# A change to a kernel

A Trainium2 kernel in raw Bass. Each change is traced through the code before it is run; then its result is given, and at the end why.

## The inputs

From the reference program:

~~~python
D_MODEL = 1024
BATCH = 1
SEQ = 1024
DEPTH = 1
DEC_BATCH = 8
DEC_SEQ = 1
PAST_LEN = 8192
PAGE_SIZE = 128
MIX_WIDTH = D_MODEL
SB_WIDTH = MIX_WIDTH // 2
SSM_WIDTH = MIX_WIDTH - SB_WIDTH
SB_HEAD_DIM = 64
SB_HEADS = SB_WIDTH // SB_HEAD_DIM
SB_BIAS_INIT = -8.0
SSM_GROUP = 16
SSM_GROUPS = SSM_WIDTH // SSM_GROUP
SSM_STATE = 64
D_FF = 2816
N_MEM = 256
X_HEADS = 4
X_HEAD_DIM = D_MODEL // X_HEADS
Q_BLOCK = 128
EPS = 1e-6
DT_MIN = 0.001
DT_MAX = 0.1
A_RE_CLIP = -1e-4
kernel_name = 'hymba_stickbreak_s5_macaron_step'
F32 = jnp.float32
~~~

The reference program's inputs, by name, type and shape:

~~~text
x_prompt: float32 [1, 1024, 1024]
x_sample: float32 [8, 1, 1024]
cache_k: float32 [1, 640, 128, 8, 64]
cache_v: float32 [1, 640, 128, 8, 64]
state_ssm_re: float32 [1, 8, 32, 64]
state_ssm_im: float32 [1, 8, 32, 64]
cache_mem_k: float32 [1, 8, 256, 4, 256]
cache_mem_v: float32 [1, 8, 256, 4, 256]
page_table: int32 [8, 64]
mem_prompt: float32 [1, 256, 1024]
g_ffn1: float32 [1, 1024]
w_ffn1_gate: float32 [1, 1024, 2816]
w_ffn1_up: float32 [1, 1024, 2816]
w_ffn1_down: float32 [1, 2816, 1024]
g_mix: float32 [1, 1024]
w_in: float32 [1, 1024, 2048]
sb_bias: float32 [1, 8]
ssm_a_re: float32 [1, 32, 64]
ssm_a_im: float32 [1, 32, 64]
ssm_log_dt: float32 [1, 32]
ssm_b_re: float32 [1, 32, 64, 16]
ssm_b_im: float32 [1, 32, 64, 16]
ssm_c_re: float32 [1, 32, 16, 64]
ssm_c_im: float32 [1, 32, 16, 64]
ssm_d: float32 [1, 512]
w_glu: float32 [1, 512, 512]
b_glu: float32 [1, 512]
g_sb_out: float32 [1, 512]
g_ssm_out: float32 [1, 512]
w_out: float32 [1, 1024, 1024]
g_xattn: float32 [1, 1024]
g_mem: float32 [1, 1024]
w_xq: float32 [1, 1024, 1024]
w_xk: float32 [1, 1024, 1024]
w_xv: float32 [1, 1024, 1024]
w_xo: float32 [1, 1024, 1024]
g_ffn2: float32 [1, 1024]
w_ffn2_gate: float32 [1, 1024, 2816]
w_ffn2_up: float32 [1, 1024, 2816]
w_ffn2_down: float32 [1, 2816, 1024]
g_final: float32 [1024]
~~~

## The kernel

This version passes the check below. Parts that the changes do not touch are left out, as marked.

~~~python
import math
from contextlib import ExitStack
import concourse.bass as bass
from concourse import mybir
from concourse.alu_op_type import AluOpType as ALU
F32 = mybir.dt.float32
F32R = mybir.dt.float32r
I32 = mybir.dt.int32
ACT = mybir.ActivationFunctionType
AX = mybir.AxisListType
ds = bass.ds
P = 128
EPS = 1e-6
KD = 8
NP = 1024
NS = 8
NT = NP + NS
# ... lines 18 to 22 left out
ALL_TILES = [(0, 344), (344, 344), (688, 344)]
# ... lines 24 to 40 left out
    def load(self, eng, n, c, src, shape=None):
# ... lines 42 to 53 left out
    def hi(self, act, n, c, turn, free=None, used=None):
        s = self.slot(n, c)
        act.wait_ge(self.landed[s], 16 * (n // self.ring + 1 if isinstance(n, int) else turn))
        if free is not None:
            act.wait_ge(free, used)
        act.activation(self.k.whi[c % W_RING][:, 0:self.width], self.slots[s][:, 0:self.width], ACT.Copy).then_inc(self.hi_done, 1)
    def lo(self, dve, n, c):
        dve.wait_ge(self.hi_done, n + 1)
        dve.tensor_tensor(self.k.wlo[c % W_RING][:, 0:self.width], self.slots[self.slot(n, c)][:, 0:self.width],
                          self.k.whi[c % W_RING][:, 0:self.width].bitcast(F32), ALU.subtract).then_inc(self.lo_done, 1)
# ... lines 64 to 81 left out
    def __init__(self, k, name, tiles, src, gain, hi, lo, square=None, acc=None, root=None, mean=None, banks=(), blocks=KD,
                 first=1):
# ... lines 84 to 93 left out
    def hi(self, act, m):
        t, k, t0, n = self.at(m)
        act.activation(self.hi_[:, k, t0:t0 + n], self.src(k, t0, n), ACT.Copy, scale=self.gain(k)).then_inc(self.hi_done, 1)
    def lo(self, v, m):
        t, k, t0, n = self.at(m)
        v.wait_ge(self.hi_done, m + 1)
        v.scalar_tensor_tensor(out=self.lo_[:, k, t0:t0 + n], in0=self.src(k, t0, n), scalar=self.gain(k),
                               in1=self.hi_[:, k, t0:t0 + n].bitcast(F32), op0=ALU.mult, op1=ALU.subtract).then_inc(self.lo_done, 1)
# ... lines 102 to 104 left out
        t0, n = self.tiles[t]
# ... lines 106 to 121 left out
    def sums(self, pe, t):
        n = self.tiles[t][1]
        pe.wait_ge(self.added, (t + 1) * (self.blocks - 1))
        if t >= len(self.banks):
            pe.wait_ge(self.averaged, t - len(self.banks) + 1)
        pe.matmul(self.k.ps[self.banks[t % len(self.banks)]][:, 0:n], self.k.ones[:, :], self.acc[:, t, 0:n],
                  start=True, stop=True).then_inc(self.summed, 1)
    def roots(self, act, t):
        t0, n = self.tiles[t]
        act.wait_ge(self.summed, t + 1)
        act.activation(self.mean_[:, t, 0:n], self.k.ps[self.banks[t % len(self.banks)]][:, 0:n], ACT.Copy, scale=1.0 / (self.blocks * P),
                       bias=EPS).then_inc(self.averaged, 1)
        act.wait_ge(self.averaged, t + 1)
        act.activation(self.root[:, t0:t0 + n], self.mean_[:, t, 0:n], ACT.Abs_reciprocal_sqrt).then_inc(self.rooted, 1)
    def invert(self, v, t):
        t0, n = self.tiles[t]
# ... lines 138 to 146 left out
        t0, n = self.tiles[t]
# ... lines 148 to 156 left out
        self.flat = acc[:, :, :].rearrange("p t n -> p (t n)")
        self.scaled = k.place("y_T", [P, KD, NT], 0)
        self.rows = k.place("y_rows", [P, 9, D], 32.25)
        self.mean, self.root, self.step = (k.at(f"y_{n}", [P, 9]) for n in ("mean", "root", "step"))
# ... lines 161 to 167 left out
        t0, n = self.tiles[t]
# ... lines 169 to 174 left out
        t0, n = self.tiles[t]
# ... lines 176 to 186 left out
    def sums(self, pe, g):
        b, m, p = self.GROUPS[g]
        pe.wait_ge(self.added, self.TILES_BEFORE[g] * (KD - 1))
        if 0 < g < 3:
            pe.wait_ge(self.averaged, g)
        for j in range(b, b + m):
            i = pe.matmul(self.k.ps[self.SUM_BANK[g]][0:p, j:j + 1], self.flat[:, j * P:j * P + p], self.k.ones[:, 0:1], start=True, stop=True)
        i.then_inc(self.summed, 1)
    def roots(self, act, g):
        b, m, p = self.GROUPS[g]
        act.wait_ge(self.summed, g + 1)
        act.activation(self.mean[0:p, b:b + m], self.k.ps[self.SUM_BANK[g]][0:p, b:b + m], ACT.Copy, scale=1.0 / D, bias=EPS).then_inc(self.averaged, 1)
        act.wait_ge(self.averaged, g + 1)
        act.activation(self.root[0:p, b:b + m], self.mean[0:p, b:b + m], ACT.Abs_reciprocal_sqrt).then_inc(self.rooted, 1)
# ... lines 201 to 213 left out
        for half in range(2):
# ... lines 215 to 265 left out
    def __init__(self, k, name, count, src, hi, lo, tiles, banks, blocks=KD, late=None, more=(), operand=None):
# ... lines 267 to 272 left out
    def bank(self, c, t):
        return self.banks[(c * len(self.tiles) + t) % len(self.banks)]
# ... lines 275 to 280 left out
    def sp(self, sp):
        self.units(sp, lambda n, c, turn: self.w.load(sp, n, c, self.src(n, c, turn - 1), self.blocks))
# ... lines 283 to 287 left out
        T = len(self.tiles)
        def hi(n, c, turn):
            self.w.hi(act, n, c, turn, self.summed, n * T + T)
# ... lines 291 to 304 left out
        at = (0, 6, 12) if self.late.count() > 15 else (0, 3, 6)
        return at.index(m) if m in at else None
# ... lines 307 to 335 left out
        T = len(self.tiles)
# ... lines 337 to 351 left out
        T = len(self.tiles)
# ... lines 353 to 386 left out
        b, at = divmod(t, self.PERIOD)
# ... lines 388 to 396 left out
        b, at = divmod(t - self.VALUES - (self.PERIOD - 1), self.PERIOD)
# ... lines 398 to 406 left out
class Decode:
# ... lines 408 to 410 left out
    VR = 8
# ... lines 412 to 438 left out
        self.sums = k.sem(f"{name}_sums")
# ... lines 440 to 443 left out
        self.v_used = k.sem(f"{name}_v_used")
# ... lines 445 to 516 left out
        last = 8 * (self.PAGES - 1)
# ... lines 518 to 528 left out
    def own_heads(self, v, b):
        v.wait_ge(self.v_used, (b + 1) * 16)
        v.wait_ge(self.logw, 2 * min(b + 2, Timetable.SCORED_HERE))
        if b == 0:
            v.wait_ge(self.consts, 11)
        v.tensor_tensor(self.own[:, :], self.k.ps[6][:, :], self.mask[:, :], ALU.mult).then_inc(self.own_done, 1)
# ... lines 535 to 555 left out
    def store(self, act, b):
        act.wait_ge(self.columns_done, b + 1)
        act.activation(self.k.osT[:, :, b:b + 1], self.k.ps[6][:, 0:4].rearrange("p (k a) -> p k a", a=1),
                       ACT.Copy).then_inc(self.stored, 1)
# ... lines 560 to 570 left out
        b, quad = divmod(n, 16)
# ... lines 572 to 581 left out
    def columns(self, pe, b):
        pe.wait_ge(self.own_done, b + 1)
        for j in range(4):
            i = pe.matmul(self.k.ps[6][:, j:j + 1], self.own[:, j * P:(j + 1) * P], self.k.ones[:, 0:1],
                          start=True, stop=True)
        i.then_inc(self.columns_done, 1)
# ... lines 588 to 596 left out
        at = lambda name, shape, kb: k.nc.alloc_sbuf_tensor_at(name, shape, F32, offset=k.x_offset + kb * 1024)
# ... lines 598 to 632 left out
class LastWeights:
    PAGES = 64
    BANK = 7
    def __init__(self, k, z):
        at = lambda name, shape, kb: k.nc.alloc_sbuf_tensor_at(name, shape, F32, offset=k.x_offset + int(kb * 1024))
# ... lines 638 to 669 left out
        self.sums, self.later, self.within, self.logw = (self.k.sem(f"lastw_{s}") for s in ("sums", "later", "within", "logw"))
# ... lines 671 to 673 left out
        last = 8 * (self.PAGES - 1)
        bank = self.k.ps[self.BANK]
# ... lines 676 to 690 left out
class Values:
    VR = 16
    FIRST = Timetable.WEIGHED_HERE
    COUNT = NS - FIRST
# ... lines 695 to 698 left out
        self.pages_in, self.weights_in, self.consts, self.v_used, self.own_done, self.columns_done, self.stored, self.exped = (
            k.sem(f"late_v_{s}") for s in ("pages_in", "weights_in", "consts", "used", "own_done", "columns", "stored", "exped"))
# ... lines 701 to 703 left out
    def load_weights(self, sp):
        sp.wait_ge(self.k.weights_kept, 16)
        sp.dma_start(self.w[0][:, :], self.k.ws_dram[0]).then_inc(self.weights_in, 16)
    def last_weights(self, act):
        act.activation(self.w[1][:, :], self.w[1][:, :], ACT.Exp).then_inc(self.exped, 1)
    FIRST_PAGES = range(VR)
    OTHERS = range(VR, COUNT * 64)
# ... lines 711 to 722 left out
    def load(self, eng, parity, pages):
        for n in pages[parity::2]:
            if n >= self.VR:
                eng.wait_ge(self.v_used, n // 4 - self.VR // 4 + 1)
            page = eng.value_load(self.pages[0:1, n:n + 1], min_val=0, max_val=639)
            eng.dma_start(self.vt[:, n % self.VR], self.values[:, ds(page, 1), :]).then_inc(self.v_in[n % self.VR], 16)
    def weigh(self, pe, n):
        b, quad = divmod(n, 16)
# ... lines 731 to 740 left out
    def own_heads(self, v, b):
        v.wait_ge(self.consts, 9)
        v.wait_ge(self.v_used, (b + 1) * 16)
        v.tensor_tensor(self.own[:, b], self.k.ps[self.BANKS[b]], self.mask[:, :], ALU.mult).then_inc(self.own_done, 1)
    def columns(self, pe, b):
        pe.wait_ge(self.own_done, b + 1)
        for j in range(4):
            i = pe.matmul(self.k.ps[self.BANKS[b]][:, j:j + 1], self.own[:, b, j * P:(j + 1) * P], self.k.ones[:, 0:1],
                          start=True, stop=True)
        i.then_inc(self.columns_done, 1)
    def store(self, act, b):
        act.wait_ge(self.columns_done, b + 1)
        act.activation(self.k.osT[:, :, self.FIRST + b:self.FIRST + b + 1],
                       self.k.ps[self.BANKS[b]][:, 0:4].rearrange("p (k a) -> p k a", a=1), ACT.Copy).then_inc(self.stored, 1)
class Kernel:
# ... lines 756 to 760 left out
    def sem(self, name):
        return self.nc.alloc_semaphore(name=name)
    def at(self, name, shape, dt=F32):
# ... lines 764 to 769 left out
    def persistent(self):
# ... lines 771 to 783 left out
        self.psum = self.ctx.enter_context(nc.psum_tensor("banks", [P, 8 * 512], F32))
        self.ps = [self.psum[:, b * 512:(b + 1) * 512] for b in range(8)]
        self.arena = self.cursor
        self.ssm_angle, self.ssm_ck, self.ssm_gt, self.ssm_rot, self.ssm_states = 13, 60, 66, 210, 28
# ... lines 788 to 790 left out
        self.rot_dram = [scratch(f"rot{i}_scratch", [P, 2048]) for i in range(2)]
# ... lines 792 to 802 left out
        columns = lambda name: self.a[name].rearrange("(k p) n -> p k n", p=P)
# ... lines 804 to 815 left out
    def samples_ahead(self):
        nc, a, o, ps, place = self.nc, self.a, self.o, self.ps, self.place
        CH, RING, NFF, FB = 256, 5, FF // 256, FF // P
        T, L, C, G = 16, 8, 16, 32
# ... lines 820 to 824 left out
        scaled = place("a_scaled", [P, 2, 512], 104)
        ac = place("a_ac", [P, 4, 512], 120)
        gT = place("a_gT", [P, FB, 32], 128)
# ... lines 828 to 842 left out
        ck = [place(f"a_ck{i}", [P, T, L + 1, C], 9 * i) for i in range(2)]
# ... lines 844 to 849 left out
        rot = [place(f"a_rot{i}", [P, T, P], 8 * i, ring=True) for i in range(2)]
        half = [place(f"a_half{i}", [P, T * P // 2], 16 + 4 * i, ring=True) for i in range(2)]
# ... lines 852 to 855 left out
        m8 = smalls[:, 288:304]
        s0 = smalls[:, 304:560]
# ... lines 858 to 880 left out
        at = {item: n for n, item in enumerate(order)}
        bank_of = lambda item: ps[5 + at[item] % 2]
        groups_of = lambda i: slice(i // 2 * 8 + i % 2, i // 2 * 8 + 8, 2)
# ... lines 884 to 894 left out
        with nc.Block() as block:
# ... lines 896 to 966 left out
                def take(item, *moves):
                    act.wait_ge(q["turned"], at[item] + 1)
                    for out, in_ in moves:
                        ins = act.activation(out, in_, ACT.Copy)
                    ins.then_inc(q["taken"], 1)
# ... lines 972 to 1023 left out
                def hi(m):
                    t, k = divmod(m, KD)
                    act.wait_ge(q["p_scaled"], m + 1)
                    if m == 0:
                        act.wait_ge(q["stored_ck"], 32)
                        act.wait_ge(q["stored_kernels"], 48)
                    act.activation(self.hhi[:, k, t * 512:(t + 1) * 512], scaled[:, m % 2], ACT.Copy).then_inc(q["p_hi"], 1)
# ... lines 1031 to 1050 left out
            def _(v):
                n_v = [0]
                def step(ins):
                    n_v[0] += 1
                    ins.then_inc(q["v"], 1)
                    v.wait_ge(q["v"], n_v[0])
                def tt(out, x, y, op):
                    step(v.tensor_tensor(out, x, y, op))
# ... lines 1059 to 1121 left out
                def outputs():
                    v.wait_ge(q["taken"], at["c", 1] + 1)
                    cmul(ck[0][:, :, :, :], ck[1][:, :, :, :], by_step(pw[:, 0], L + 1), by_step(pw[:, 1], L + 1),
                         by_state(craw[0], L + 1), by_state(craw[1], L + 1), full(tmp[0], L + 1), full(tmp[1], L + 1), minus_im=True)
                    assert n_v[0] == self.ssm_ck, n_v[0]
# ... lines 1127 to 1240 left out
            def _(pe):
                mm = pe.matmul
# ... lines 1243 to 1247 left out
                def sums(j):
                    pe.wait_ge(q["squared"], j + 1)
                    for k in range(KD):
                        i = mm(SUMS, self.ones[:, :], sq[:, k * NS:(k + 1) * NS], start=k == 0, stop=k == KD - 1)
                    i.then_inc(q["sums"], 1)
# ... lines 1253 to 1282 left out
                for c in range(NFF):
# ... lines 1284 to 1303 left out
                    for i_ in KERNELS(c):
# ... lines 1305 to 1307 left out
                        for m in range(4):
                            t_, e = i_ // 2 * 4 + m, i_ % 2
# ... lines 1310 to 1363 left out
    def ffn1(self):
# ... lines 1365 to 1367 left out
        T, N, GROUPS, DOWNS, DR = 2, NP, FF // 256, 2 * KD, 2
# ... lines 1369 to 1371 left out
        ghi = self.at(f"{name}_ghi", [P, 2, N], F32R)
        glo = self.at(f"{name}_glo", [P, 2, N], F32R)
        sg = self.at(f"{name}_silu", [P, T, 512])
        gt = self.at(f"{name}_g", [P, T, 512])
        GATE, UP = (0, 1), (2, 3)
# ... lines 1377 to 1395 left out
        def weight_unit(n):
            kind, i, f = units[n]
# ... lines 1398 to 1404 left out
        def freed(n):
            kind, i, f = units[n - 3]
# ... lines 1407 to 1410 left out
        with nc.Block() as block:
            @block.sync
            def _(sp):
                def load(n):
                    if n < len(units):
                        src, parts = weight_unit(n)
                        w.load(sp, n, n % 6, src, parts)
# ... lines 1418 to 1441 left out
            def _(act):
# ... lines 1443 to 1445 left out
                def hi(n):
                    w.hi(act, n, n % 6, n // 2 + 1, *(freed(n) if n >= 3 else (None, None)))
# ... lines 1448 to 1547 left out
            def _(pe):
                pe.sem_inc(down_ps, 1)
                def unit_tile(kind, i, f, t):
# ... lines 1551 to 1555 left out
                    bank = (UP if is_up else GATE)[t]
# ... lines 1557 to 1612 left out
    def seven_operands(self, name):
        H, KH = NT // 2, KD // 2
        block = KH * H * 4 / 1024
        where = {"b11": (4, 5), "t2": (6, 7), "t3": (0, 1), "t4": (2, 12), "b21": (3, 8), "t1": (9, 13), "b22": (10, 11)}
        hi = [self.place(f"{name}_{x}_hi", [P, KH, H], block * h, F32R) for x, (h, _) in where.items()]
        lo = [self.place(f"{name}_{x}_lo", [P, KH, H], block * l, F32R) for x, (_, l) in where.items()]
        sums = {x: self.place(f"{name}_{x}", [P, KH, H], block * (16 if x == "t3" else l)) for x, (_, l) in where.items()}
        return hi, lo, [sums[x] for x in where], self.place(f"{name}_acc", [P, 3, 344], 14 * block)
    def seven_ahead(self, proj, gain):
        tiles = ALL_TILES
        H, KH = NT // 2, KD // 2
        B11, T2, T3, T4, _, T1, _ = range(7)
        hi, lo, total, acc = self.seven = self.seven_operands("ffn2")
# ... lines 1626 to 1678 left out
    def ffn_by_seven(self, name, gate, up, down, gain):
        a, ps = self.a, self.ps
        tiles = ALL_TILES
        T, N = len(tiles), NT
        GROUPS = FF // 256
        TILES_DOWN = KD * T
        H, S, KH = NT // 2, NT // 4, KD // 2
# ... lines 1686 to 1690 left out
        ghi = self.at(f"{name}_ghi", [P, 2, N], F32R)
        glo = self.at(f"{name}_glo", [P, 2, N], F32R)
# ... lines 1693 to 1703 left out
        final = Final(self, tiles, y_acc, y_square)
# ... lines 1705 to 1710 left out
        X, Y, Z = (self.psum[:, b * 512:(b + 2) * 512].rearrange("p (a n) -> p a n", a=2)[:, :, 0:S] for b in (0, 2, 4))
        SLOT = [[X, Y, Z, Y, X, Z, Y], [X, Z, Y, Z, X, Y, Z]]
        cols = lambda x, half: x[:, half * H:(half + 1) * H].rearrange("p (a n) -> p a n", a=2)
# ... lines 1714 to 1734 left out
        with self.nc.Block() as block:
# ... lines 1736 to 1749 left out
            def _(act):
                def split(i, ph, o):
# ... lines 1752 to 1847 left out
            def _(v):
                def low(i, ph, o):
                    n = 7 * ph + o
                    v.wait_ge(w_hi, i * LOS + (n + 1))
                    ins = v.tensor_tensor(half_slot(self.wlo, n), SOURCE[o], half_slot(self.whi, n).bitcast(F32), ALU.subtract)
# ... lines 1853 to 2083 left out
        self.last = last = LastKeys(self, self.place("last_q", [P, 512], 132), self.place("last_pages", [1, 64], 134, I32))
# ... lines 2085 to 2120 left out
    def attention(self):
# ... lines 2122 to 2140 left out
        S = {n: self.sem(f"at_{n}") for n in names}
        stores = [self.sem(f"at_stores{r}") for r in range(2)]
        last = self.last_weights
        last.begin_sums()
        self.X = nc.alloc_sbuf_tensor_at("s_X", [P, 32, P + 40], F32, offset=self.x_offset)
# ... lines 2146 to 2162 left out
        with nc.Block() as block:
            @block.sync
            def _(sp):
                sp.dma_start(bias[:, :], a["sb_bias"].rearrange("(a n) -> a n", a=1).to_broadcast([P, 8])).then_inc(S["bias_in"], 16)
# ... lines 2167 to 2179 left out
                for j in range(PAIRS):
                    for name, rows, done in (("k_prompt", ktm, "k_rows"), ("v_prompt", vtm, "v_rows")):
                        sp.wait_ge(S[done], j * 2 + 2)
# ... lines 2183 to 2186 left out
            def _(pool):
# ... lines 2188 to 2192 left out
                pool.memset(self.X[:, :, P:], 0.0).then_inc(self.x_cleared, 1)
            @block.scalar
            def _(act):
# ... lines 2196 to 2216 left out
                def take(item):
# ... lines 2218 to 2229 left out
                    else:
# ... lines 2231 to 2234 left out
                        act.activation(wT[:, s % 2, h, n0:n1], ps[4 + n % 2][:, 0:n1 - n0], ACT.Copy).then_inc(S["taken"], 1)
# ... lines 2236 to 2270 left out
            def _(pe):
# ... lines 2272 to 2287 left out
                def turn(item):
                    n = number[item]
                    if n >= 2:
# ... lines 2291 to 2293 left out
                        else:
                            pe.wait_ge(S["taken"], sum(x[0] == "turn" for x in items[:n - 1]))
# ... lines 2296 to 2308 left out
                def values(s):
# ... lines 2310 to 2316 left out
                    pe.wait_ge(S["taken"], sum(x[0] == "turn" for x in items[:number[of_step(s)[-1]] + 1]))
# ... lines 2318 to 2326 left out
                for i in range(STEPS + 3):
# ... lines 2328 to 2332 left out
                    for c in range(2):
                        if 2 <= i < STEPS + 2 and c < len(chunks(i - 2)):
                            for item in of_chunk(i - 2, c):
                                turn(item)
# ... lines 2337 to 2339 left out
                        values(i - 3)
    def ssm(self):
        nc, a, o, ps = self.nc, self.a, self.o, self.ps
        T, L, C, G = 16, 8, 16, 32
        XW, SW = P + 40, P + 1
        place = self.place
        rot = [place(f"s_rot{i}", [P, T, P], 8 * i) for i in range(2)]
        ck = [place(f"s_ck{i}", [P, T, L + 1, C], 81 + 9 * i) for i in range(2)]
        gm = self.gm
        toep = place("s_toep", [P, G, P], 115)
        smalls = place("s_smalls", [P, 560], 131)
# ... lines 2351 to 2414 stand in the diff
                glu.w.next_stage(sp, 4, "m")
                sp.wait_ge(q["ystores"], 64)
            @block.gpsimd
            def _(pool):
                pool.memset(toep[:, :, :], 0.0).then_inc(q["cleared"], 1)
                late_v.prepare(pool)
                late_v.load(pool, 0, late_v.OTHERS)
            @block.scalar
            def _(act):
                glu.credits_drain(act)
                def take(kind, i, out, in_, func=ACT.Copy, last=True, **kw):
                    act.wait_ge(q["quad"], kinds[kind] + i + 1)
                    ins = act.activation(out, in_, func, **kw)
                    if last:
                        ins.then_inc(q["taken"], 1)
                def bank(kind, i):
                    return ps[(kinds[kind] + i) % 4]
                late_v.last_weights(act)
                for i in range(16):
                    b = bank("gsum", i)[:, 0:2 * XW].rearrange("p (i n) -> p i n", i=2)
# ... lines 2435 to 2469 stand in the diff
                        act.wait_ge(q["gated"], m - 1)
                    act.activation(sig[:, m % 2, 0:size], ps[bank_][:, 0:size], ACT.Sigmoid,
                                   bias=self.b_glu[:, n:n + 1]).then_inc(glu.drained, 1)
                glu.act(act, gate, ahead=False)
            @block.vector
            def _(v):
                glu.credits_dve(v)
                n_v = [0]
                def step(ins):
                    n_v[0] += 1
                    ins.then_inc(q["v"], 1)
                    v.wait_ge(q["v"], n_v[0])
                def tt(out, x, y, op):
                    step(v.tensor_tensor(out, x, y, op))
                def cmul(re, im, ar, ai, br, bi, t0, t1, minus_im=False):
                    tt(t0, ar, br, ALU.mult)
                    tt(t1, ai, bi, ALU.mult)
                    tt(re, t0, t1, ALU.subtract)
                    tt(t0, ar, bi, ALU.mult)
                    tt(t1, ai, br, ALU.mult)
                    if minus_im:
# ... lines 2491 to 2545 stand in the diff
                    v.tensor_tensor(self.ossm[:, n, t0:t0 + size], sig[:, m % 2, 0:size], gT[:, n, t0:t0 + size],
                                    ALU.mult).then_inc(q["gated"], 1)
                glu.dve(v, gated, ahead=False)
            @block.tensor
            def _(pe):
                def quad(kind, i):
                    n = kinds[kind] + i
                    if n >= 4:
                        pe.wait_ge(q["taken"], n - 3)
                    return ps[n % 4]
                def done(ins):
                    ins.then_inc(q["quad"], 1)
                mm, turn = pe.matmul, pe.transpose
                pe.wait_ge(self.x_built, 16 * 80)
                pe.wait_ge(self.gm_in, 32)
                for t_ in range(T):
                    b = quad("gsum", t_)
                    for j in range(2):
                        for e in range(2):
                            ins = mm(b[e * 64:e * 64 + 64, j * XW:(j + 1) * XW], gm[j][:, t_, e * 64:e * 64 + 64], X[:, 2 * t_ + e], start=True, stop=True)
                    done(ins)
                quads_of_values = iter(range(Values.COUNT * 16))
                def weigh(count):
                    for _ in range(count):
# ... lines 2570 to 2620 stand in the diff
        off = (self.ring_start if ring else self.arena) + int(kb * 1024) // 32 * 32
        size = 4
        for n in shape[1:]:
            size *= n
        assert off + size <= (self.ring_end if ring else self.nc.sbuf_usable_end), name
        return self.nc.alloc_sbuf_tensor_at(name, shape, dt, offset=off)
    def memory(self):
        nc, a, o, ps = self.nc, self.a, self.o, self.ps
        NM = 256
        place = self.place
        rows = self.m_rows
        mT = place("m_T", [P, KD, NM], 8)
# ... lines 2633 to 2642 left out
        halves = [Late(self, "mns", [(NP, NS)], lambda k, t0, n: self.oT[:, k, t0:t0 + n], None, None, None,
# ... lines 2644 to 2654 left out
        with nc.Block() as block:
# ... lines 2656 to 2685 left out
            def _(v):
# ... lines 2687 to 2689 left out
                def drain(n, c, t, t0, size, bank):
                    dst = (self.mkT, mvT)[n % 2]
                    v.tensor_tensor(dst[:, n // 2, :], ps[bank][:, 0:size], late.inverse_rms(0), ALU.mult).then_inc(proj.drained, 1)
# ... lines 2693 to 2706 left out
            def _(pe):
# ... lines 2708 to 2720 left out
                pe.wait_ge(halves[1].averaged, 3)
# ... lines 2722 to 2729 left out
    def add_product(self, name, weight, hi, lo, next_stage, late=None, after=None, ahead=None):
# ... lines 2731 to 2734 left out
        with nc.Block() as block:
# ... lines 2736 to 2745 left out
            def _(v):
                proj.credits_dve(v)
                proj.credits_drain(v)
                def add(n, c, t, t0, size, bank):
                    x = self.xT[:, ds(n, 1), t0:t0 + size]
                    v.tensor_tensor(x, x, self.ps[bank][:, 0:size].rearrange("p (a n) -> p a n", a=1), ALU.add).then_inc(proj.drained, 1)
# ... lines 2752 to 2755 left out
    def mix(self):
        place = self.place
        hi = place("mix_hi", [P, KD, NT], 0, F32R)
        lo = place("mix_lo", [P, KD, NT], 81, F32R)
        late = Late(self, "mix_n", ALL_TILES, lambda k, t0, n: (self.oT, self.ossm)[k // 4][:, k % 4, t0:t0 + n],
                    lambda k: self.gains[:, 6, k:k + 1], hi, lo)
        self.add_product("mix", "w_out", hi, lo, "xq", late, lambda sp: sp.wait_ge(self.memory_stored, 32))
    def cross_queries(self):
        nc, a, place = self.nc, self.a, self.place
# ... lines 2765 to 2775 left out
        with nc.Block() as block:
# ... lines 2777 to 2783 left out
            def _(v):
                proj.credits_dve(v)
                proj.credits_drain(v)
                def drain(n, c, t, t0, size, bank):
# ... lines 2788 to 2793 left out
    def cross(self):
        nc, a, ps, place = self.nc, self.a, self.ps, self.place
# ... lines 2796 to 2801 left out
        sums = place("c_sums", [P, 2, 4], 44.8)
# ... lines 2803 to 2821 left out
        with nc.Block() as block:
            @block.sync
            def _(sp):
                def load(n):
                    if n >= 4:
                        sp.wait_ge(q["reduced"], n - 3)
                    sp.dma_start(cache[:, n % 4], a["cache_mem_k"][n].rearrange("(b p) n -> p b n", p=P)).then_inc(cache_in[n % 4], 16)
                def load_v(b):
                    sp.dma_start(values[b], a["cache_mem_v"][b].rearrange("(b p) n -> p b n", p=P)).then_inc(v_in[b], 16)
                def query(n):
                    if n >= 2:
                        sp.wait_ge(q["product"], n - 1)
                    sp.dma_start(qb[:, n % 2], self.xq_dram[n:n + 1, :].to_broadcast([P, D])).then_inc(qb_in[n % 2], 16)
# ... lines 2835 to 3059 left out
~~~

## The check

Each version is built for the chip and then run in the instruction-level simulator with its race detector on. The run must end, and the outputs must be finite and agree with the reference within bounds. A version can fail by a data race, a semaphore race, a deadlock, NaN or inf, wrong values, a read of memory that it has not written, or a refusal by the build. The simulator fills memory that was never written with NaN and refuses most reads of bytes that still belong to an earlier tile.

## Change 1, to the kernel above

~~~diff
--- before.py
+++ after.py
@@ -2351,64 +2351,71 @@
         gsm = place("s_gsm", [P, 2, T, NS], 133.5)
         sn = place("s_sn", [P, 4, NS, T], 134.5)
         srows = place("s_srows", [P, 4, P], 136.5)
-        ys = place("s_ys", [NS, 512], 138.5)
+        ys = place("s_ys", [NS, 512], 43.25)
         pw = smalls[:, 0:288].rearrange("p (i k t) -> p i k t", i=2, k=L + 1)
         m8 = smalls[:, 288:304]
         s0 = smalls[:, 304:560].rearrange("p (i b t) -> p i b t", i=2, b=NS)
         X = self.X
-        t = [place(f"s_t{i}", [P, T * P], at) for i, at in enumerate((16, 24, 99, 107))]
+        t = [place(f"s_t{i}", [P, T * P], at) for i, at in enumerate((16, 24))]
+        t += [place(f"s_t{2 + i}", [P, T // 2 * P], 99 + 4 * i) for i in range(2)]
+        decay = place("s_decay", [P, T, P], 107)
         S = [place("s_S0", [P, T, SW], 33), nc.alloc_sbuf_tensor_at("s_S1", [P, T, SW], F32, offset=self.x_offset + 22 * 1024)]
-        yg = place("s_yg", [P, L, 512], 0)
+        yg = place("s_yg", [P, L, 512], 48)
         gT = place("s_gT", [P, 4, NT], 16)
         ghi = place("s_ghi", [P, 4, NT], 33, F32R)
         glo = place("s_glo", [P, 4, NT], 81, F32R)
         self.ossm = place("ossm", [P, 4, NT], 125.5)
-        sig = place("s_sig", [P, 2, 344], 50)
+        sig = place("s_sig", [P, 2, 344], 52)
         self.first_half = Late(self, "mn0", [(0, 344), (344, 344), (688, 336)], lambda k, t0, n: self.oT[:, k, t0:t0 + n], None, None,
-                               None, place("s_nsquare", [P, 6, 344], 48), place("s_nacc", [P, 3, 344], 56.09375),
+                               None, place("s_nsquare", [P, 6, 344], 0), place("s_nacc", [P, 3, 344], 8.09375),
                                place("s_nroot", [P, NT], 103), place("s_nmean", [P, 3, 344], 107.25), [4, 5], blocks=4)
         self.m_rows = place("m_rows", [P, 2, D], 0)
         vw = place("s_vw", [P, 512], 41.25)
         late_v = Values(self, place("s_vt", [P, Values.VR, 512], 0, ring=True), vw, self.last_weights,
-                        place("s_vown", [P, Values.COUNT, 512], 99), place("s_vmask", [P, 512], 45.5),
+                        place("s_vown", [P, Values.COUNT, 512], 111.5), place("s_vmask", [P, 512], 138.5),
                         place("s_vpages", [1, Values.COUNT * 64], 80.125, I32))
         glu = Project(self, "glu", 4, lambda n, c, half: a["w_glu"].rearrange("(k p) n -> p k n", p=P)[:, :, n * P:(n + 1) * P],
                       ghi, glo, ALL_TILES, [0, 1, 2, 3, 4, 5], blocks=4, operand=lambda pe, t: pe.wait_ge(q["split_lo"], t + 1))
-        names = ("rot_in", "ck_in", "smalls_in", "toep_in", "cleared", "quad", "taken", "v", "ystores", "split_hi",
+        names = ( "ck_in", "smalls_in", "toep_in", "cleared", "quad", "taken", "v", "ystores", "split_hi",
                  "split_lo", "gated", "scaled")
         q = {n: self.sem(f"s_{n}") for n in names}
         groups_of = lambda i: slice(i // 2 * 8 + i % 2, i // 2 * 8 + 8, 2)
+        halves = (slice(0, T // 2), slice(T // 2, T))
+        READY, PER_HALF, FINAL = 10, 14, 4
+        rot_in = [self.sem(f"s_rot_in{h}") for h in range(2)]
         quads, kinds = 0, {}
-        for kind, n in (("gsum", 16), ("final", 1), ("y", 8), ("ysample", 8), ("turn", 9)):
+        for kind, n in (("gsum", 16), ("ysample", 8), ("y", 8), ("final", 1), ("turn", 9)):
             kinds[kind] = quads
             quads += n
         with nc.Block() as block:
             @block.sync
             def _(sp):
                 late_v.load_pages(sp)
-                late_v.load_weights(sp)
-                for i in range(2):
-                    sp.dma_start(rot[i][:, :, :].rearrange("p t n -> p (t n)"), self.rot_dram[i]).then_inc(q["rot_in"], 16)
                 sp.dma_start(smalls[:, :], self.smalls_dram).then_inc(q["smalls_in"], 16)
-                sp.wait_ge(late_v.pages_in, 16)
-                late_v.load(sp, 1, late_v.FIRST_PAGES)
+                for h, half in enumerate(halves):
+                    for i in range(2):
+                        sp.dma_start(rot[i][:, half].rearrange("p t n -> p (t n)"),
+                                     self.rot_dram[i][:, h * T // 2 * P:(h + 1) * T // 2 * P]).then_inc(rot_in[h], 16)
+                    if h == 0:
+                        late_v.load_weights(sp)
+                        sp.wait_ge(late_v.pages_in, 16)
+                        late_v.load(sp, 1, late_v.FIRST_PAGES)
                 for i in range(2):
                     sp.dma_start(ck[i][:, :, :, :].rearrange("p t k c -> p (t k c)"), self.ck_dram[i]).then_inc(q["ck_in"], 16)
                 sp.wait_ge(q["cleared"], 1)
                 taps = self.kg_dram.rearrange("c (g n) -> c g n", g=G)
-                others = late_v.OTHERS
                 for l in range(L):
                     sp.dma_start(toep[l * C:(l + 1) * C, :, l * C:P], taps[:, :, 0:(L - l) * C]).then_inc(q["toep_in"], 16)
-                    late_v.load(sp, 1, others[4 * l:4 * l + 4])
-                late_v.load(sp, 1, others[4 * L:])
+                late_v.load(sp, 1, late_v.OTHERS)
                 sp.wait_ge(q["taken"], kinds["final"] + 1)
                 for j, dst in enumerate(("ssm_re_prompt", "ssm_im_prompt")):
                     sp.dma_start(o[dst].rearrange("g p -> (g p)").rearrange("(r x) -> r x", x=P), srows[0:T, j]).then_inc(q["ystores"], 16)
                 for j, dst in enumerate(("ssm_re_sample", "ssm_im_sample")):
                     sp.dma_start(o[dst].rearrange("b (t x) -> (b t) x", x=P), srows[:, 2 + j]).then_inc(q["ystores"], 16)
                 sp.wait_ge(q["taken"], kinds["turn"])
+                sp.wait_ge(late_v.v_used, 16 * Values.COUNT - 3)
+                glu.sp(sp)
                 sp.wait_ge(late_v.v_used, 16 * Values.COUNT)
-                glu.sp(sp)
                 sp.dma_start(self.xT[:, :, :].rearrange("p k n -> p (k n)"), self.x_dram).then_inc(self.x_back, 16)
                 sp.wait_ge(q["taken"], kinds["turn"] + 9)
                 sp.dma_start(self.m_rows[:, :, :], a["mem_prompt"].rearrange("(b p) n -> p b n", p=P)).then_inc(self.rows_ahead, 16)
@@ -2435,35 +2442,36 @@
                     for j in range(2):
                         take("gsum", i, S[j][:, i, 1:SW], b[:, j, 0:P], last=False)
                     take("gsum", i, gsm[:, :, i], b[:, :, XW - NS:XW])
-                for t_ in range(2):
-                    self.first_half.squares(act, t_)
-                take("final", 0, srows[0:T, 0:2].rearrange("p i x -> p (i x)"), bank("final", 0)[0:T, 0:2 * P], last=False)
-                take("final", 0, srows[:, 2:4].rearrange("p i x -> p (i x)"), bank("final", 0)[:, 2 * P:4 * P])
-                self.first_half.squares(act, 2)
-                for i in range(8):
-                    if i == 2:
-                        for t_ in range(3):
-                            self.first_half.roots(act, t_)
-                    take("y", i, yg[:, :, :].rearrange("p l (g c) -> p g l c", c=C)[:, groups_of(i)],
-                         bank("y", i).rearrange("p (g l c) -> p g l c", g=4, l=L), ACT.Gelu_apprx_tanh)
                 for i in range(8):
                     take("ysample", i, ys[:, :].rearrange("p (g c) -> p g c", c=C)[:, groups_of(i)],
                          bank("ysample", i)[0:NS].rearrange("p (g n) -> p g n", g=4)[:, :, 0:C], ACT.Gelu_apprx_tanh)
                 for i in range(8):
-                    if i == 6:
-                        for n in range(2):
-                            glu.w.hi(act, n, n, 1)
+                    take("y", i, yg[:, :, :].rearrange("p l (g c) -> p g l c", c=C)[:, groups_of(i)],
+                         bank("y", i).rearrange("p (g l c) -> p g l c", g=4, l=L), ACT.Gelu_apprx_tanh)
+                    if i >= 4 and i < 7:
+                        act.wait_ge(q["v"], READY + 2 * PER_HALF)
+                        self.first_half.squares(act, i - 4)
+                take("final", 0, srows[0:T, 0:2].rearrange("p i x -> p (i x)"), bank("final", 0)[0:T, 0:2 * P], last=False)
+                take("final", 0, srows[:, 2:4].rearrange("p i x -> p (i x)"), bank("final", 0)[:, 2 * P:4 * P])
+                for t_ in range(2):
+                    self.first_half.roots(act, t_)
+                for i in range(8):
                     take("turn", i, gT[:, :, i:NP:L], bank("turn", i).rearrange("p (k n) -> p k n", k=4))
+                    if i == 3:
+                        self.first_half.roots(act, 2)
                 take("turn", 8, gT[:, :, NP:NT], bank("turn", 8)[:, 0:4 * NS].rearrange("p (k n) -> p k n", k=4))
-                for b in range(Values.COUNT):
-                    late_v.store(act, b)
-                act.wait_ge(q["scaled"], 12)
+                late_v.store(act, 0)
                 act.wait_ge(q["taken"], kinds["turn"] + 9)
-                act.wait_ge(q["ystores"], 64)
                 for t_, (t0, n) in enumerate(ALL_TILES):
                     act.activation(ghi[:, :, t0:t0 + n], gT[:, :, t0:t0 + n], ACT.Copy).then_inc(q["split_hi"], 1)
                     if t_ == 0:
-                        glu.w.hi(act, 2, 2, 2)
+                        act.wait_ge(late_v.v_used, 16 * Values.COUNT)
+                        for n_ in range(2):
+                            glu.w.hi(act, n_, n_, 1)
+                glu.w.hi(act, 2, 2, 2)
+                late_v.store(act, 1)
+                act.wait_ge(q["scaled"], 12)
+                act.wait_ge(q["ystores"], 64)
                 def gate(n, c, tt, t0, size, bank_):
                     m = n * 3 + tt
                     if m >= 2:
@@ -2491,55 +2499,65 @@
                         step(v.scalar_tensor_tensor(out=im, in0=t0, scalar=-1.0, in1=t1, op0=ALU.mult, op1=ALU.subtract))
                     else:
                         tt(im, t0, t1, ALU.add)
-                v3 = lambda x: x[:, :].rearrange("p (t j) -> p t j", t=T)
-                R0, R1 = rot[0][:, :, :], rot[1][:, :, :]
-                g0, g1 = S[0][:, :, 1:SW], S[1][:, :, 1:SW]
-                v.wait_ge(q["rot_in"], 32)
-                v.wait_ge(q["smalls_in"], 16)
-                v.wait_ge(q["taken"], kinds["gsum"] + 16)
-                tt(v3(t[2]), R0, g0, ALU.mult)
-                tt(v3(t[3]), R1, g1, ALU.mult)
-                tt(v3(t[0]), v3(t[2]), v3(t[3]), ALU.add)
-                tt(v3(t[2]), R0, g1, ALU.mult)
-                tt(v3(t[3]), R1, g0, ALU.mult)
-                tt(v3(t[1]), v3(t[2]), v3(t[3]), ALU.subtract)
-                step(v.tensor_copy(v3(t[2]), m8.rearrange("p (t a) -> p t a", a=1).to_broadcast([P, T, P])))
-                step(v.memset(v3(t[2])[:, :, 0:1], 0.0))
-                for i in range(2):
-                    step(v.tensor_tensor_scan(t[i][:, :], t[2][:, :], t[i][:, :], 0.0, ALU.mult, ALU.add))
-                tt(v3(t[2]), R0, v3(t[0]), ALU.mult)
-                tt(v3(t[3]), R1, v3(t[1]), ALU.mult)
-                tt(g0, v3(t[2]), v3(t[3]), ALU.subtract)
-                tt(v3(t[2]), R0, v3(t[1]), ALU.mult)
-                tt(v3(t[3]), R1, v3(t[0]), ALU.mult)
-                tt(g1, v3(t[2]), v3(t[3]), ALU.add)
+                def states(h, half):
+                    flat = slice(h * T // 2 * P, (h + 1) * T // 2 * P)
+                    v3 = lambda x: x.rearrange("p (t j) -> p t j", j=P)
+                    R0, R1 = rot[0][:, half], rot[1][:, half]
+                    g0, g1 = S[0][:, half, 1:SW], S[1][:, half, 1:SW]
+                    t0, t1, t2, t3 = t[0][:, flat], t[1][:, flat], t[2][:, :], t[3][:, :]
+                    tt(v3(t2), R0, g0, ALU.mult)
+                    tt(v3(t3), R1, g1, ALU.mult)
+                    tt(t0, t2, t3, ALU.add)
+                    tt(v3(t2), R0, g1, ALU.mult)
+                    tt(v3(t3), R1, g0, ALU.mult)
+                    tt(t1, t2, t3, ALU.subtract)
+                    for x in (t0, t1):
+                        step(v.tensor_tensor_scan(x, decay[:, half].rearrange("p t j -> p (t j)"), x, 0.0, ALU.mult, ALU.add))
+                    tt(v3(t2), R0, v3(t0), ALU.mult)
+                    tt(v3(t3), R1, v3(t1), ALU.mult)
+                    tt(g0, v3(t2), v3(t3), ALU.subtract)
+                    tt(v3(t2), R0, v3(t1), ALU.mult)
+                    tt(v3(t3), R1, v3(t0), ALU.mult)
+                    tt(g1, v3(t2), v3(t3), ALU.add)
                 for i in range(2):
                     step(v.memset(S[i][:, :, 0:1], 0.0))
+                v.wait_ge(q["smalls_in"], 16)
+                step(v.tensor_copy(decay[:, :, :], m8.rearrange("p (t a) -> p t a", a=1).to_broadcast([P, T, P])))
+                step(v.memset(decay[:, :, 0:1], 0.0))
                 ar, ai = (pw[:, i, 1:2].to_broadcast([P, NS, T]) for i in range(2))
                 cmul(sn[:, 0], sn[:, 1], ar, ai, s0[:, 0], s0[:, 1], sn[:, 2], sn[:, 3])
+                assert n_v[0] == READY, n_v[0]
+                for h, half in enumerate(halves):
+                    v.wait_ge(rot_in[h], 32)
+                    v.wait_ge(q["taken"], kinds["gsum"] + half.stop)
+                    states(h, half)
+                    assert n_v[0] == READY + (h + 1) * PER_HALF, n_v[0]
                 for i in range(2):
                     tt(sn[:, i], sn[:, i], gsm[:, i].rearrange("p t b -> p b t"), ALU.add)
                 for i in range(2):
                     step(v.tensor_copy(sn[:, 2 + i, 0], S[i][:, :, P:P + 1].rearrange("p t a -> p (t a)")))
-                assert n_v[0] == self.ssm_states, n_v[0]
+                assert n_v[0] == READY + 2 * PER_HALF + FINAL, n_v[0]
                 for t_ in range(3):
                     self.first_half.adds(v, t_)
+                late_v.own_heads(v, 0)
+                def split(t_):
+                    t0, n = ALL_TILES[t_]
+                    v.wait_ge(q["split_hi"], t_ + 1)
+                    v.tensor_tensor(glo[:, :, t0:t0 + n], gT[:, :, t0:t0 + n], ghi[:, :, t0:t0 + n].bitcast(F32),
+                                    ALU.subtract).then_inc(q["split_lo"], 1)
+                split(0)
+                for n in range(2):
+                    glu.w.lo(v, n, n)
+                split(1)
+                split(2)
+                glu.w.lo(v, 2, 2)
+                late_v.own_heads(v, 1)
                 for t_ in range(3):
                     self.first_half.invert(v, t_)
                     t0, n = self.first_half.tiles[t_]
                     for k in range(4):
                         x = self.oT[:, k, t0:t0 + n]
                         v.tensor_tensor(x, x, self.first_half.inverse_rms(t_), ALU.mult).then_inc(q["scaled"], 1)
-                for b in range(Values.COUNT):
-                    late_v.own_heads(v, b)
-                for n in range(2):
-                    glu.w.lo(v, n, n)
-                for t_, (t0, n) in enumerate(ALL_TILES):
-                    v.wait_ge(q["split_hi"], t_ + 1)
-                    v.tensor_tensor(glo[:, :, t0:t0 + n], gT[:, :, t0:t0 + n], ghi[:, :, t0:t0 + n].bitcast(F32),
-                                    ALU.subtract).then_inc(q["split_lo"], 1)
-                    if t_ == 0:
-                        glu.w.lo(v, 2, 2)
                 def gated(n, c, tt_, t0, size, bank_):
                     m = n * 3 + tt_
                     v.wait_ge(glu.drained, 6 + m + 1)
@@ -2570,51 +2588,60 @@
                         n = next(quads_of_values, None)
                         if n is not None:
                             late_v.weigh(pe, n)
-                weigh(13)
-                pe.wait_ge(q["v"], self.ssm_states)
+                def outputs(kind, i):
+                    b = quad(kind, i)
+                    for m in range(4):
+                        t_, e = i // 2 * 4 + m, i % 2
+                        g = 2 * t_ + e
+                        r = slice(e * 64, e * 64 + 64)
+                        cols = slice(m * P, (m + 1) * P)
+                        if kind == "y":
+                            out, x, states = b[:, cols], X[:, g, 0:P], [S[j][r, t_, 0:P] for j in range(2)]
+                        else:
+                            cols = slice(m * P, m * P + C)
+                            out, x, states = b[0:NS, cols], X[:, g, P:P + NS], [s0[r, j, :, t_] for j in range(2)]
+                        steps = L if kind == "y" else 1
+                        mm(out, x, toep[:, g, 0:steps * C], start=True, stop=False)
+                        for j in range(2):
+                            ins = mm(out, states[j], ck[j][r, t_, 1:steps + 1].rearrange("p k c -> p (k c)"), start=False, stop=j == 1)
+                    done(ins)
+                weigh(4)
+                pe.wait_ge(q["toep_in"], 16 * L)
+                pe.wait_ge(q["ck_in"], 32)
+                pe.wait_ge(q["smalls_in"], 16)
+                for i in range(8):
+                    outputs("ysample", i)
+                    weigh(i % 2)
+                for i in range(8):
+                    if i % 4 == 0:
+                        pe.wait_ge(q["v"], READY + (i // 4 + 1) * PER_HALF)
+                    outputs("y", i)
+                    weigh(2)
+                for t_ in range(2):
+                    self.first_half.sums(pe, t_)
+                pe.wait_ge(q["v"], READY + 2 * PER_HALF + FINAL)
                 b = quad("final", 0)
                 for i in range(2):
                     turn(b[0:T, i * P:(i + 1) * P], sn[:, 2 + i, 0], self.ident[:, :])
                 for i in range(2):
                     ins = turn(b[:, (2 + i) * P:(3 + i) * P], sn[:, i].rearrange("p b t -> p (b t)"), self.ident[:, :])
                 done(ins)
-                pe.wait_ge(q["toep_in"], 16 * L)
-                pe.wait_ge(q["ck_in"], 32)
-                for kind in ("y", "ysample"):
-                    for i in range(8):
-                        b = quad(kind, i)
-                        for m in range(4):
-                            t_, e = i // 2 * 4 + m, i % 2
-                            g = 2 * t_ + e
-                            r = slice(e * 64, e * 64 + 64)
-                            cols = slice(m * P, (m + 1) * P)
-                            if kind == "y":
-                                out, x, s = b[:, cols], X[:, g, 0:P], [S[j][r, t_, 0:P] for j in range(2)]
-                            else:
-                                cols = slice(m * P, m * P + C)
-                                out, x, s = b[0:NS, cols], X[:, g, P:P + NS], [s0[r, j, :, t_] for j in range(2)]
-                            steps = L if kind == "y" else 1
-                            mm(out, x, toep[:, g, 0:steps * C], start=True, stop=False)
-                            for j in range(2):
-                                ins = mm(out, s[j], ck[j][r, t_, 1:steps + 1].rearrange("p k c -> p (k c)"), start=False, stop=j == 1)
-                        done(ins)
-                        if kind == "y" and i == 1:
-                            for t_ in range(3):
-                                self.first_half.sums(pe, t_)
-                        weigh(1)
-                pe.wait_ge(q["taken"], kinds["turn"])
+                pe.wait_ge(q["taken"], kinds["y"] + 8)
                 for l in range(8):
-                    weigh(1)
                     b = quad("turn", l)
                     for m in range(4):
                         ins = turn(b[:, m * P:(m + 1) * P], yg[:, l, m * P:(m + 1) * P], self.ident[:, :])
                     done(ins)
+                    weigh(1)
+                    if l == 1:
+                        self.first_half.sums(pe, 2)
                 b = quad("turn", 8)
                 for m in range(4):
                     ins = turn(b[:, m * NS:(m + 1) * NS], ys[:, m * P:(m + 1) * P], self.ident[0:NS, 0:NS])
                 done(ins)
-                for b in range(Values.COUNT):
-                    late_v.columns(pe, b)
+                weigh(32)
+                late_v.columns(pe, 0)
+                late_v.columns(pe, 1)
                 pe.wait_ge(q["taken"], kinds["turn"] + 9)
                 glu.pe(pe)
     def place(self, name, shape, kb, dt=F32, ring=False):
~~~

### Trace

1. Hunks in order.
 - Placement: `ys` 138.5 → 43.25, `yg` 0 → 48, `sig` 50 → 52, `s_nsquare` 48 → 0, `s_nacc` → 8.09375, `s_vown` 99 → 111.5, `s_vmask` 45.5 → 138.5; `t[2]`, `t[3]` halved; new `decay`.
 - Names: `q["rot_in"]` becomes two semaphores `rot_in[h]`; `kinds` reordered; `READY, PER_HALF, FINAL`.
 - Sync: `rot` loaded in halves, weights load moved, `OTHERS` loaded after all toep DMAs, `glu.sp` gated by `v_used >= 16*COUNT-3`.
 - ScalarE: takes reordered, squares/roots moved, gT split before `store(1)`.
 - VectorE: states per half, own_heads/split/invert reordered.
 - TensorE: `outputs`, new weigh distribution, ysample before y, final after y.

2. DVE counts. Memsets of S 2, decay 2, `cmul` 6: 10 = READY. `states`: 6 + 2 + 6 = 14 = PER_HALF. The end: 2 + 2 = 4 = FINAL. The totals are 24, 38, 42, so the asserts hold. The old order gave 28, equal to `ssm_states`. Every step waits on its own count, so same-engine reads after writes are ordered.

3. Half arithmetic. `h * T // 2 * P` gives 0, 1024, 2048, matching `rot[i][:, half]` of 8×128. `t0 = t[0][:, flat]` and `t2` are both 1024 wide. The scan restarts at each j = 0 because `decay[:, :, 0:1]` is 0. DVE waits `rot_in[h] >= 32` (two DMAs each on that semaphore) and `taken >= 8`, then 16. Can a partial count pass? 32 is the full total for each semaphore, so no.

4. Quads. kinds: gsum 0, ysample 16, y 24, final 32, turn 33, end 42. PE issues gsum, ysample, y, final, turn; ScalarE takes the same order. Bank n%4 waits `taken >= n-3`. The first `last=False` take of final leaves one increment per quad. Matched.

5. Operands of y. Trips i = 0..3 read `t_` 0..7, after `v >= 24`; i = 4..7 read `t_` 8..15, after `v >= 38`. Column 0 of S was memset within READY. ysample reads `s0`, ck, toep, X; PE now waits `smalls_in`, `ck_in`, `toep_in`. Closed.

6. Values quads: 4 + 4 (odd ysample trips) + 16 + 8 = 32, with `weigh(32)` finding none left. The first 4 quads use the 16 `FIRST_PAGES`. Page 127 waits `v_used >= 31-4+1 = 28`, reached at turn l = 3. Does SP stalled there block PE? Toep and ck DMAs were issued before; turns need only `taken`, and ScalarE waits `ystores` only after `store(1)`. No cycle.

7. Memory in KiB from the arena.
 - rot 0–16, t0/t1 16–32, S0 33–41.06, vw 41.25–43.25, ys 43.25–45.25, yg 48–64.
 - t2 99–103, t3 103–107, decay 107–115, toep 115–131, smalls 131–133.19, gsm to 134.5, sn to 136.5, srows to 138.5, vmask to 140.5.
 - yg is first written after all gsum takes, so even a gm inside 48–64 has been read.

8. nsquare 0–8.06 and nacc 8.09–12.13 lie over rot. ScalarE waits `v >= 38`, past the last rot read, before the first square. Nine of the twelve squares pass through six places, so later ones need adds; DVE reaches `adds` through step 42 without needing ScalarE further. No deadlock.

9. nroot 103–107.03 and nmean 107.25–111.28 lie over t3 and decay. Roots wait for `summed`, which follows `added`, which follows all states. vown[0] 111.5–113.5 is over decay, written after the scans on DVE. vown[1] 113.5–115.5 also covers the start of toep. `own_heads(1)` waits `v_used >= 32`; that last quad follows every y matmul on PE, where matmuls complete in program order according to the Trainium skill's TensorE page. Closed.

10. Sums. Tiles 0 and 1 use banks 4 and 5. Tile 2 waits `averaged >= 1`, from `roots(act, 0)` after the final take and before turn 0. PE issues final and turns 0 and 1 before `sums(pe, 2)`. ScalarE's `roots(2)` follows turn 3, by which time PE can reach `sums(2)`. No cycle.

11. ghi 33–49.13 covers S0, vw, ys and the start of yg. ScalarE waits `columns_done >= 1` in `store(0)`, behind `v_used >= 16` (all uses of w[0]), then `taken >= 42` (all turn reads). gT 16–32.13 lies over t0/t1, first written after PE's wait for v = 42. glo 81–97.13 lies over ck, written after split_hi. sig 52–54.69 is written after the turns.

12. ossm 125.5–141.63 covers toep, smalls, srows and the new vmask. ScalarE waits `ystores >= 64` before the gates, and `gated` on DVE waits for `drained`. vmask is last read by `own_heads(1)`, earlier on DVE and ordered through own_done, columns(1) and glu.pe. Closed.

13. `v_used >= 29` before `glu.sp`. Quads 29, 30, 31 still read vt places 4..15, which is ring 8–32 KiB. Do the glu loads land there? `glu.w.hi(act, 2, 2, 2)` and ffn1's `n // 2 + 1` indicate two landing slots, 4 KiB each at 8 blocks: 8 KiB, exactly the freed vt places 0..3 if they head the ring. whi writes wait for `v_used >= 32`, which fits whi following the slots. The slot addresses are left out; the printed numbers agree with a safe layout but do not prove it.

14. End handshake. PE columns(0) needs own_done 1; ScalarE store(0) then splits tile 0; DVE split(0), lo(0), lo(1). Load 2 needs its landing slot, read only by hi and lo of unit 0. ScalarE issues tiles 1 and 2 and `hi(2)` before `store(1)`, so DVE passes lo(2), reaches own_heads(1), and PE columns(1) proceeds. `scaled >= 12` is met by DVE with no need of the gates. No cycle.

15. `m_rows` DMA writes 0–8 after `taken >= 42`. Adds are ordered before through `roots(2)`. `invert` now runs possibly later; its body is left out. A scratch in nsquare would race, but root, mean and acc all lie outside 0–8. No printed line shows a conflict.

16. xT's load waits `taken >= 33` and `v_used >= 32`: X, S1 and w[1] are read by then. Semaphores grow by one; the total is left out.

17. Weighing: no fault follows from printed lines. The riskiest access is the glu weight load over vt after 29 quads; quad 28's release of places 0..3, with `v_used >= 16 * Values.COUNT` kept before whi, closes it given the inferred slot layout. The scratch of `invert` is the second doubt. The forecast is a pass.

Verdict before the run: it passes the check (chance of passing: 82 in 100).

### Result

The version passed the check.

## Why change 1 passed

A near version failed with a semaphore race:

~~~text
SemaphoreRace: SP (I-25740) increments semaphore 160:s_rot_in from 32 to 48 and is not ordered after DVE (I-27853)'s wait for it >= 32, which can be met by SP (I-25623) (incremented it to 16), SP (I-25624) (incremented it to 32) and also by SP (I-25624) (incremented it to 32) and this update: on hardware the wait may pass after either.
~~~

From that version to this one (the hunks that bear on the fault; 4 others are left out):

~~~diff
--- before.py
+++ after.py
@@ -2377,5 +2377,5 @@
         glu = Project(self, "glu", 4, lambda n, c, half: a["w_glu"].rearrange("(k p) n -> p k n", p=P)[:, :, n * P:(n + 1) * P],
                       ghi, glo, ALL_TILES, [0, 1, 2, 3, 4, 5], blocks=4, operand=lambda pe, t: pe.wait_ge(q["split_lo"], t + 1))
-        names = ("rot_in", "ck_in", "smalls_in", "toep_in", "cleared", "quad", "taken", "v", "ystores", "split_hi",
+        names = ( "ck_in", "smalls_in", "toep_in", "cleared", "quad", "taken", "v", "ystores", "split_hi",
                  "split_lo", "gated", "scaled")
         q = {n: self.sem(f"s_{n}") for n in names}
@@ -2383,4 +2383,5 @@
         halves = (slice(0, T // 2), slice(T // 2, T))
         READY, PER_HALF, FINAL = 10, 14, 4
+        rot_in = [self.sem(f"s_rot_in{h}") for h in range(2)]
         quads, kinds = 0, {}
         for kind, n in (("gsum", 16), ("ysample", 8), ("y", 8), ("final", 1), ("turn", 9)):
@@ -2395,5 +2396,5 @@
                     for i in range(2):
                         sp.dma_start(rot[i][:, half].rearrange("p t n -> p (t n)"),
-                                     self.rot_dram[i][:, h * T // 2 * P:(h + 1) * T // 2 * P]).then_inc(q["rot_in"], 16)
+                                     self.rot_dram[i][:, h * T // 2 * P:(h + 1) * T // 2 * P]).then_inc(rot_in[h], 16)
                     if h == 0:
                         late_v.load_weights(sp)
@@ -2528,5 +2529,5 @@
                 assert n_v[0] == READY, n_v[0]
                 for h, half in enumerate(halves):
-                    v.wait_ge(q["rot_in"], 32 * (h + 1))
+                    v.wait_ge(rot_in[h], 32)
                     v.wait_ge(q["taken"], kinds["gsum"] + half.stop)
                     states(h, half)
~~~

The easiest place to break was the split load of `rot`. SP issues four DMAs, two per half, and never waits for the first pair before issuing the second: `late_v.load_weights(sp)` and the wait on `late_v.pages_in` between them order nothing about `rot`. DVE starts on half 0 while half 1 may still be landing.

The kernel stays right because each half counts alone: `.then_inc(rot_in[h], 16)` and `v.wait_ge(rot_in[h], 32)`. Two DMAs of 16 make exactly 32, so the wait needs both in full.

The near version put all four on `q["rot_in"]` and waited `32 * (h + 1)`. Its message shows this: I-25623 and I-25624 bring the semaphore to 16 and 32, and I-25740 (by its place, likely the first DMA of half 1) raises it from 32 to 48, unordered after DVE's wait I-27853 for 32. On hardware that wait could pass with one half-0 DMA incomplete, and the first multiplies would read `rot` columns not yet landed.

The rule comes from the message. The Trainium skill's DMA page agrees: two DMAs in flight on one semaphore can fill each other's count. The four other hunks between the two versions are not printed here and were not run separately; the message names only `s_rot_in`, and the printed hunks change every use of it.

The trace in hindsight. The forecast was right. Step 3 decided it: two DMAs on each semaphore, and "32 is the full total for each semaphore". Recounted: 10, 24, 38 and 42 DVE steps; 4 + 4 + 16 + 8 = 32 quads; page 127 waits for 28; 16 * 2 - 3 = 29.

Step 13 inferred the landing slots and the place of `whi`; step 15 left `invert` open; steps 8, 11 and 16 also lean on left-out bodies or totals. The pass settles for the checker the `vt` overlap, the `invert` doubt and the semaphore total. Step 17 called the `glu` load the riskiest access, while the near run broke at `rot_in`.

To carry over. When one load is split into parts that are waited for separately, check that the DMAs of a later part cannot add to the semaphore that an earlier part's wait counts, unless their issue is ordered after that wait or after the increments that it counts.
